# A change to a kernel

A Trainium2 kernel in raw Bass. Each change is traced through the code before it is run; then its result is given, and at the end why.

## The inputs

From the reference program:

~~~python
D_MODEL = 2048
BATCH = 1
SEQ = 256
DEPTH = 2
CHUNK = 64
QBLOCK = 128
N_MIXERS = 2
N_SB_LAYERS = (DEPTH + 1) // 2
N_ML_LAYERS = DEPTH // 2
EPS = 1e-6
SB_HEADS = 16
SB_HEAD_DIM = D_MODEL // SB_HEADS
SB_WIDTH = SB_HEADS * SB_HEAD_DIM
ML_HEADS = 8
ML_QK_DIM = (D_MODEL // 2) // ML_HEADS
ML_V_DIM = D_MODEL // ML_HEADS
ML_QK_WIDTH = ML_HEADS * ML_QK_DIM
ML_V_WIDTH = ML_HEADS * ML_V_DIM
ML_IN_WIDTH = 2 * ML_QK_WIDTH + 2 * ML_V_WIDTH + 2 * ML_HEADS
N_GROUPS = 4
EXPERTS_PER_GROUP = 8
N_EXPERTS = N_GROUPS * EXPERTS_PER_GROUP
TOP_K = 2
EXPERT_FF = D_MODEL // 8
kernel_name = "hybrid_stickbreaking_mlstm_hmoe"
_drawn_inputs = setup_inputs
def setup_inputs(seed: int = 0) -> dict:
    key = jax.random.key(seed)
    ks = jax.random.split(key, 20)
    f32 = jnp.float32
    nrm = lambda k, shape, scale: jax.random.normal(k, shape, f32) * scale
    x = nrm(ks[0], (BATCH, SEQ, D_MODEL), 1.0)
    norm_mix = 1.0 + nrm(ks[1], (DEPTH, D_MODEL), 0.01)
    norm_ffn = 1.0 + nrm(ks[2], (DEPTH, D_MODEL), 0.01)
    norm_final = 1.0 + nrm(ks[3], (D_MODEL,), 0.01)
    sb_w_in = nrm(ks[4], (N_SB_LAYERS, D_MODEL, 3 * SB_WIDTH), D_MODEL ** -0.5)
    sb_w_out = nrm(ks[5], (N_SB_LAYERS, SB_WIDTH, D_MODEL), SB_WIDTH ** -0.5)
    ml_w_in = nrm(ks[6], (N_ML_LAYERS, D_MODEL, ML_IN_WIDTH), D_MODEL ** -0.5)
    ml_b_i = nrm(ks[7], (N_ML_LAYERS, ML_HEADS), 0.1)
    ml_b_f = jnp.linspace(3.0, 6.0, ML_HEADS, dtype=f32)[None, :] + nrm(ks[8], (N_ML_LAYERS, ML_HEADS), 0.1)
    ml_g_head = 1.0 + nrm(ks[9], (N_ML_LAYERS, ML_V_WIDTH), 0.01)
    ml_w_out = nrm(ks[10], (N_ML_LAYERS, ML_V_WIDTH, D_MODEL), ML_V_WIDTH ** -0.5)
    moe_w_group = nrm(ks[11], (DEPTH, D_MODEL, N_GROUPS), D_MODEL ** -0.5)
    moe_b_group = nrm(ks[12], (DEPTH, N_GROUPS), 0.01)
    moe_w_expert = nrm(ks[13], (DEPTH, D_MODEL, N_EXPERTS), D_MODEL ** -0.5)
    moe_b_expert = nrm(ks[14], (DEPTH, N_EXPERTS), 0.01)
    moe_w1 = nrm(ks[15], (DEPTH, N_EXPERTS, D_MODEL, EXPERT_FF), D_MODEL ** -0.5)
    moe_w3 = nrm(ks[16], (DEPTH, N_EXPERTS, D_MODEL, EXPERT_FF), D_MODEL ** -0.5)
    moe_w2 = nrm(ks[17], (DEPTH, N_EXPERTS, EXPERT_FF, D_MODEL), EXPERT_FF ** -0.5)
    return {"x": x, "norm_mix": norm_mix, "norm_ffn": norm_ffn, "norm_final": norm_final,
            "sb_w_in": sb_w_in, "sb_w_out": sb_w_out,
            "ml_w_in": ml_w_in, "ml_b_i": ml_b_i, "ml_b_f": ml_b_f, "ml_g_head": ml_g_head,
            "ml_w_out": ml_w_out,
            "moe_w_group": moe_w_group, "moe_b_group": moe_b_group,
            "moe_w_expert": moe_w_expert, "moe_b_expert": moe_b_expert,
            "moe_w1": moe_w1, "moe_w3": moe_w3, "moe_w2": moe_w2}
def setup_inputs(seed=0):
    import zlib
    import numpy as np
    out = dict(_drawn_inputs(seed))
    spreads = {}
    factors = {'norm_final': 34.599,
     'ml_b_i': 64.0,
     'ml_g_head': 13.208,
     'moe_b_group': 2.768,
     'moe_b_expert': 2.706}
    for name, (base, spread) in spreads.items():
        noise = np.random.default_rng([zlib.crc32(name.encode()), seed]).standard_normal(out[name].shape)
        drawn = base * np.exp(spread * noise) if base else spread * noise
        out[name] = __import__('jax').numpy.asarray(drawn.astype(out[name].dtype))
    for name, factor in factors.items():
        out[name] = (out[name] * factor).astype(out[name].dtype)
    return out
~~~

## The kernel

This version passes the check below. Parts that the changes do not touch are left out, as marked.

~~~python
from contextlib import ExitStack
import numpy as np
import concourse.bass as bass
from concourse import mybir
F32 = mybir.dt.float32
F32R = mybir.dt.float32r
I32 = mybir.dt.int32
ALU = mybir.AluOpType
ACT = mybir.ActivationFunctionType
AX = mybir.AxisListType.X
P = 128
D = 2048
T = 256
TB = T // P
KT = D // P
EPS = 1e-6
SB_HEADS, SB_DH = 16, 128
# ... lines 18 to 20 left out
FF = D // 8
# ... lines 22 to 25 left out
HILO = 3
SLOT = 2048
# ... lines 28 to 30 left out
CSLOT = 4
TRI = 384
CLAMP = 40.0
SBG = 4
MLG = 2
NGROUP = 4
GATE_M = 5 * ML_HEADS
# ... lines 38 to 41 left out
BANKS = ["T0", "T1", "A0", "A1", "G0", "G1", "S0", "S1"]
ARENA = 5920
# ... lines 44 to 50 left out
MIX_SLOTS = 12 * NGROUP + 16
# ... lines 52 to 55 left out
            (38, "suffix", 2), (42, "suffix", 3), (50, "out", 2), (54, "out", 3)]
FIRST_STEPS = [(1 + n, "squares", n) for n in range(8)] + [(13, "rstd", 0), (27, "row", 0)]
ROUTER_STEPS = [(66, "turn", 0), (74, "turn", 1), (82, "logits", 0), (90, "logits", 1), (104, "turn", 2),
# ... lines 59 to 64 stand in the diff
def schedule(steps, slots, ends, scale=1.0, more=(), split_from=2):
    found = [(8 * (j - 2), 0, "split", j) for j in range(split_from, slots)]
    found += [(int(at * scale), 1 + n / 100, name, k) for n, (at, name, k) in enumerate(steps)]
    found += [(at, 0.5, "chunk", c) for c, at in enumerate(ends)]
    found += [(at, 2, name, k) for at, name, k in more]
    return [(at, name, k) for at, _, name, k in sorted(found)]
TURN_BANKS = (("T0", "T1", "A0", "A1", "S0", "S1", "T0", "T1"), ("T0", "T1", "A0", "A1", "T0", "T1", "S0", "S1"))
GROUP_ENDS = (32, 64, 96)
FIRST_X_ENDS = (40, 64, 96)
# ... lines 74 to 82 stand in the diff
    first = {}
    def phase(name, **n):
        first[name] = dict(total)
        for k, v in n.items():
            for b in BANKS:
                if b == k or b[0] == k:
                    total[b] += v
    phase("scales", S=1)
    for layer in (0, 1):
        phase(("norm_mix", layer), T=2, A=1, S=1)
# ... lines 93 to 99 stand in the diff
        phase(("gather", layer), G=2)
        phase(("moe", layer), G=5 * NQUAD - 2, A=2 * NQUAD, T=2 * NQUAD, S=4 * NQUAD)
    return first
def build(nc, x_in, norm_mix, norm_ffn, norm_final, sb_w_in, sb_w_out, ml_w_in, ml_b_i, ml_b_f,
          ml_g_head, ml_w_out, moe_w_group, moe_b_group, moe_w_expert, moe_b_expert,
          moe_w1, moe_w3, moe_w2, out):
    first_use = bank_uses()
    ctx = ExitStack()
    with ctx:
        place = [(nc.sbuf_base + 63) // 64 * 64]
        def at(name, offset, shape, dt=F32):
            return nc.alloc_sbuf_tensor_at(name, shape, dt, offset=offset)
        def sb(name, shape, dt=F32):
            size = 4 * int(np.prod(shape[1:]))
            offset = place[0]
            place[0] += (size + 63) // 64 * 64
            return at(name, offset, shape, dt)
        def sem(name):
            return ctx.enter_context(nc.semaphore(name))
        KB = 1024
        x = sb("x", [P, TB, D])
        expert_scale = sb("expert_scale", [P, 2, KT])
        scales = sb("scales", [P, 5, KT])
        ident = sb("ident", [P, P])
        before = sb("before", [P, P])
        ones = sb("ones", [P, P])
        fold = sb("fold", [P, CAP])
        iota = sb("iota", [P, CAP])
        thresholds = sb("thresholds", [1, T // CAP - 1])
        router_w = sb("router_w", [P, KT, ROUTER])
        router_b = sb("router_b", [P, ROUTER])
        gate_hi = sb("gate_hi", [P, KT * 2 * ML_HEADS], F32R)
        gate_lo = sb("gate_lo", [P, KT * 2 * ML_HEADS], F32R)
        gate_b = sb("gate_b", [ML_HEADS, 2])
        sumsq_c = sb("sumsq_c", [P, TB, XC])
        sumsq = sb("sumsq", [P, TB])
        mean_eps = sb("mean_eps", [P, TB])
        rstd = sb("rstd", [P, TB])
        neg_rstd = sb("neg_rstd", [P, TB])
        newton = sb("newton", [P, TB])
        extra_f = sb("extra_f", [1, 1])
        extra_i = sb("extra_i", [1, 1], I32)
        count_max = sb("count_max", [1, 1])
        count_lt = sb("count_lt", [1, T // CAP - 1])
        rows_at = place[0]
# ... lines 145 to 152 stand in the diff
        place[0] += (RING - 1) * 8 * KB
        ring = at("ring", ring_at, [P, RING, SLOT])
        last_scale = ring[:, 12, :]
        w_hi = at("w_hi", ring_at + 3 * 8 * KB, [P, HILO, SLOT], F32R)
        w_lo = at("w_lo", ring_at + 6 * 8 * KB, [P, HILO, SLOT], F32R)
        o_lo = at("o_lo", ring_at + 9 * 8 * KB, [P, KT, T], F32R)
        arena_three = at("arena_three", ring_at + 11 * 8 * KB, [P, 4096])
        arena = sb("arena", [P, ARENA])
        turned_slots = at("turned_slots", turned_at, [P, PLACES - RING, SLOT])
# ... lines 162 to 166 left out
        class Region:
            def __init__(self, whole):
                self.whole, self.at = whole, 0
            def __call__(self, *shape):
                n = int(np.prod(shape))
                view = self.whole[:, self.at:self.at + n]
                self.at += n
                assert self.at <= self.whole.shape[1], self.at
# ... lines 175 to 177 left out
        rstd_row = arena[:, ARENA - T:]
# ... lines 179 to 181 left out
        qT, kT = r(SBG, T), r(SBG, T)
# ... lines 183 to 197 left out
        qkT = r(MLG, 2, T)
# ... lines 199 to 201 left out
        r.at = at_rows + 7 * T
# ... lines 203 to 205 left out
        r.at = at_rows
# ... lines 207 to 219 left out
        r.at = SLOT + KT * P + 2 * COLS
# ... lines 221 to 228 left out
        psum = {b: ctx.enter_context(nc.psum_tensor(f"psum_{b}", [P, 512], F32)) for b in BANKS}
        filled = {b: sem(f"filled_{b}") for b in BANKS}
        emptied = {b: sem(f"emptied_{b}") for b in BANKS}
# ... lines 232 to 236 left out
        split_read = sem("split_read")
# ... lines 238 to 270 left out
        gate_log = sem("gate_log")
        gate_rows = sem("gate_rows")
        gate_exp = sem("gate_exp")
# ... lines 274 to 279 stand in the diff
        gated_ready = sem("gated_ready")
        group_shift = sem("group_shift")
        group_exp = sem("group_exp")
# ... lines 283 to 291 left out
        over = [{n: sem(f"over_{n}_{layer}") for n in (
            "slots", "rows_filled", "rows", "spread_filled", "spread", "w_loaded", "w_used", "acc",
            "turned", "exp", "hid", "y", "scattered", "done")} for layer in (0, 1)]
        out_ready = sem("out_ready")
        out_stored = sem("out_stored")
        block = ctx.enter_context(nc.Block())
# ... lines 298 to 308 stand in the diff
        def value_chunk(layer):
# ... lines 310 to 316 stand in the diff
            return bank, chunk_filled(layer, i, c, b), psum[bank][:, :], v_raw[:, b, :]
        def mix_slot(layer, i, j):
            return i * 12 + (layer * MIX_SLOTS + j)
        def slot_place(j):
            return (j + 2) % RAW
        def split_was_read(layer, i, j):
            if j < 0:
                i, j = i - 1, j + 12
            if isinstance(i, int) and i == NGROUP:
                c, n = OUT_ORDER[j]
# ... lines 327 to 336 stand in the diff
            former = layer * -(-(MIX_SLOTS - j % RAW) // RAW)
            act.wait_ge(raw_loaded[j % RAW], i * (16 * 12 // RAW) + 16 * (former + j // RAW + 1))
            if not (isinstance(i, int) and i == 0 and j < HILO):
                act.wait_ge(*split_was_read(layer, i, j - HILO))
            act.copy(w_hi[:, slot_place(j), :], ring[:, slot_place(j), :]).then_inc(hi_made, 1)
        def split_lo(dve, layer, i, j):
            dve.wait_ge(hi_made, mix_slot(layer, i, j) + 1)
            dve.tensor_tensor(w_lo[:, slot_place(j), :], ring[:, slot_place(j), :], w_hi[:, slot_place(j), :].bitcast(F32),
                              ALU.subtract).then_inc(lo_made, 1)
        def half_slot(tensor, j, half):
            return tensor[:, slot_place(j), half * (SLOT // 2):(half + 1) * (SLOT // 2)]
        def half_lo(eng, j, half):
            return eng.tensor_tensor(half_slot(w_lo, j, half), half_slot(ring, j, half),
                                     half_slot(w_hi, j, half).bitcast(F32), ALU.subtract)
        def first_slot_hi(act, half):
            act.wait_ge(raw_loaded[0] if half else first_half_loaded, 16)
            act.copy(half_slot(w_hi, 0, half), half_slot(ring, 0, half)).then_inc(hi_made if half else first_half_hi, 1)
# ... lines 354 to 356 left out
        def overflow_passes(eng, layer, expert, after=None):
# ... lines 358 to 377 left out
        def w13_tile(i, q, k):
            j = 4 * q + 2 * (k // 8)
            one, three = places_of(i)[j], places_of(i)[j + 1]
# ... lines 381 to 387 left out
        def _(sp_eng):
            def mix_stream(layer, i, slots=range(12)):
                w = (ml_w_in if layer else sb_w_in)[0].rearrange("(k p) n -> p k n", p=P)
                for j in slots:
# ... lines 392 to 396 left out
                    if layer and c == 0:
                        part, k8 = j // 2, 8 * (j % 2)
                        dst = ring[:, slot_place(j), :].rearrange("p (k n) -> p k n", k=8)
                        src = w[:, k8:k8 + 8, bass.ds(i * FF + part * ML_HEADS * ML_DQ, FF)]
                    else:
                        dst = ring[:, slot_place(j), :].rearrange("p (k n) -> p k n", k=4)
                        src = w[:, k0:k0 + 4, bass.ds(i * COLS + c * D, COLS)]
                    sp_eng.dma_start(dst, src).then_inc(raw_loaded[j % RAW], 16)
            def out_stream(layer):
                w = (ml_w_out if layer else sb_w_out)[0].rearrange("(k p) n -> p k n", p=P)
                for j, (c, n) in enumerate(OUT_ORDER):
                    sp_eng.wait_ge(lo_made, mix_slot(layer, NGROUP, j) + (1 - RAW))
# ... lines 409 to 412 left out
                    if j in AT_ATTENDED:
                        sp_eng.wait_ge(filled["T1"], first_use["mix", layer]["T1"] + (3 if layer else 2) * NGROUP)
# ... lines 415 to 421 left out
            def moe_load(layer, i, j):
                n = places_of(i)[j]
                dst = place_view(n)
# ... lines 425 to 428 left out
                elif isinstance(i, int) and i == NQUAD - 1 and j >= 5 * QUAD:
                    dc, k0 = 2 + (j - 5 * QUAD) // 2, 2 * (i * QUAD + 2 * (j % 2))
                    dst = dst[:, 0, :].rearrange("p (k n) -> p k n", k=4)
                    src = moe_w2[layer].rearrange("e (k p) n -> p (e k) n", p=P)[:, k0:k0 + 4, dc * COLS:(dc + 1) * COLS]
                else:
# ... lines 434 to 436 left out
                    dst = dst.rearrange("p s (k n) -> p s k n", k=2)
                sp_eng.dma_start(dst, src).then_inc(slot_loaded[n], 16)
            def first_two_quads(layer):
# ... lines 440 to 443 left out
                for m, j in enumerate((8, 9, 16)):
                    sp_eng.wait_ge(lo_made, mix_slot(layer, NGROUP, last + m) + 1)
                    load(0, j)
                for m, j in enumerate((12, 6, 10)):
                    sp_eng.wait_ge(*split_was_read(layer, NGROUP, last + m))
# ... lines 449 to 534 left out
        def _(pool):
# ... lines 536 to 597 left out
            for hd in range(ML_HEADS):
                pool.wait_ge(decay_exp, hd + 1)
                keep_causal(diagonals(decay[:, hd, :]), False).then_inc(decay_masked, 1)
            pool.wait_ge(filled["G1"], first_use["moe", 1]["G1"] + 10)
            pool.dma_start(last_scale[:, :], norm_final.partition_broadcast(P)).then_inc(last_scale_loaded, 16)
        @block.tensor
        def _(pe):
            def claim(b, n):
                if not (isinstance(n, int) and n == 0):
                    pe.wait_ge(emptied[b], n)
            def mm(dst, lhsT, rhs, start, stop):
                return pe.matmul(dst, lhsT, rhs, start=start, stop=stop, skip_group_check=True)
# ... lines 610 to 615 left out
            def turn_x(layer, units):
                for u in units:
                    if layer == 0:
                        pe.wait_ge(x_loaded[u // 2], 16)
                    if layer:
                        for b in range(TB):
                            pe.wait_ge(emptied[f"S{b}"], first_use["moe", 0][f"S{b}"] + 4 * (NQUAD - 1) + u // 2 + 1)
# ... lines 623 to 637 left out
            def router_step(layer, step, c):
                base = first_use["norm_ffn", layer]
                if step == "turn one":
# ... lines 641 to 647 left out
                    last.then_inc(filled[f"A{b}"], 1)
                    return
                if step == "logits one":
                    b = c
                    pe.wait_ge(emptied[f"A{b}"], base[f"A{b}"] + XC)
# ... lines 653 to 665 left out
                else:
# ... lines 667 to 669 left out
                    for n in range(2):
                        pe.wait_ge(emptied[f"A{n}"], base[f"A{n}"] + c + 1)
# ... lines 672 to 675 left out
            def gates_logits():
# ... lines 677 to 679 left out
                dst = psum["T0"][0:GATE_M, 0:T]
# ... lines 681 to 687 left out
            def gates_turn():
# ... lines 689 to 691 left out
                claim("T1", base["T1"])
# ... lines 693 to 698 left out
            def gates_spread(hd):
                bank = ("A0", "A1")[hd % 2]
                if hd == 0:
                    pe.wait_ge(ones_set, 1)
                claim(bank, first_use["gates", 1][bank] + hd // 2)
                mm(psum[bank][:, 0:T], selector[:, hd, :], g_m, True, True).then_inc(filled[bank], 1)
            def three(dst, rows, b, k, w, first, last_one):
                hi, lo = rows
                t = slice(b * P, (b + 1) * P)
                mm(dst, hi[:, k, t], w_hi[:, w[0], w[1]], first, False)
                mm(dst, hi[:, k, t], w_lo[:, w[0], w[1]], False, False)
                return mm(dst, lo[:, k, t], w_hi[:, w[0], w[1]], False, last_one)
            def three_turned(dst, k, w, first, last_one):
                mm(dst, w_hi[:, w[0], w[1]], xT_hi[:, k, :], first, False)
                mm(dst, w_hi[:, w[0], w[1]], xT_lo[:, k, :], False, False)
                return mm(dst, w_lo[:, w[0], w[1]], xT_hi[:, k, :], False, last_one)
            def project(layer, i, event):
                base = first_use["mix", layer]
                for j in range(12):
# ... lines 718 to 725 stand in the diff
                        pe.wait_ge(lo_made, mix_slot(layer, i, j) + 1)
                    if layer and c == 0:
# ... lines 728 to 745 stand in the diff
                            order = [(2 * n + m, kk) for kk0 in (0, 2) for n in range(2) for kk in (kk0, kk0 + 1)
                                     for m in range(2)]
                        for hd, kk in order:
                            k = (j % 4) * 4 + kk
                            if isinstance(i, int) and i == 0 and j == 1 and kk == 0 and hd % 2 == 0:
                                turn_x(layer, (4, 5) if hd == 0 else (6, 7))
                            if hd % 2 == 0:
                                if kk == 0:
                                    begin(hd // 2)
                                if isinstance(i, int) and i == 0 and c == 0 and hd == 0 and kk % 2 == 0:
                                    wait_turned(layer, (k // 2,))
# ... lines 757 to 763 stand in the diff
                            if k == KT - 1 and hd % 2 == 1:
                                last.then_inc(filled[bank], 1)
                    else:
                        for b in range(TB):
                            begin(b)
# ... lines 769 to 785 stand in the diff
                if step == "score":
                    if k == 0:
                        wait_chunk(0, g, 0)
                        wait_chunk(0, g, 1)
                    claim(a, g * 2 + base[a] + k // 2)
                    mm(psum[a][:, 0:T], kT[:, k, 0:P], qT[:, k, :], True, False)
                    mm(psum[a][:, T:TRI], kT[:, k, P:T], qT[:, k, P:T], False, True).then_inc(filled[a], 1)
# ... lines 793 to 798 left out
                if step == "out":
# ... lines 800 to 802 left out
                    claim(t, g * 2 + base[t] + k // 2)
                    v = v_raw[:, :, k * SB_DH:(k + 1) * SB_DH]
                    mm(psum[t][:, 0:T], v[:, 0, :], prob[:, k % 2, 0:T], True, False)
                    mm(psum[t][:, P:T], v[:, 1, :], prob[:, k % 2, T:TRI], False, True).then_inc(filled[t], 1)
            def ml_step(g, step, k):
                base = first_use["mix", 1]
# ... lines 809 to 815 stand in the diff
                    mm(psum[a][:, T:TRI], kk[:, P:T], q[:, P:T], False, True).then_inc(filled[a], 1)
                if step == "num":
                    if k == 0:
                        wait_chunk(1, g, 1)
                    pe.wait_ge(weights_ready, g * MLG + k + 1)
                    claim("T0", g * 3 + base["T0"] + k)
                    claim("T1", g * 3 + base["T1"] + k)
# ... lines 823 to 826 left out
                if step == "join":
                    pe.wait_ge(gated_ready, g * MLG + k + 1)
                    claim(t, g * 3 + base[t] + 2)
# ... lines 830 to 834 left out
            def mix(layer):
                step = ml_step if layer else sb_step
                def first_group(m):
                    for at_, name, k in SCHEDULES[layer, "first"]:
                        if at_ == m:
                            if name == "row":
                                rstd_rows(layer)
                            elif name == "gates":
                                gates_logits()
                            elif name == "columns":
# ... lines 845 to 859 left out
            def project_out(layer, event):
                base = first_use["out", layer]
                for j, (c, n) in enumerate(OUT_ORDER):
                    banks = [f"{'GS'[c % 2]}{b}" for b in range(TB)]
# ... lines 864 to 866 left out
                    if j in (0, 6):
                        for t in ("T0", "T1"):
                            per = 3 if layer else 2
                            pe.wait_ge(emptied[t], first_use["mix", layer][t] + per * (NGROUP if j else NGROUP - 1))
                    pe.wait_ge(lo_made, mix_slot(layer, NGROUP, j) + 1)
# ... lines 872 to 874 left out
                    for m, (kk, b) in enumerate(order):
# ... lines 876 to 879 left out
                        if k == KT - 1:
                            last.then_inc(filled[banks[b]], 1)
                    if n != 3:
                        last.then_inc(split_read, 1)
# ... lines 884 to 925 left out
            def quad(layer, i, more):
# ... lines 927 to 934 left out
                def turn_gated():
                    pe.wait_ge(disp_gated, i + (layer * NQUAD + 1))
                    for b in range(TB):
                        claim(f"G{b}", i * 5 + base[f"G{b}"])
                        pe.transpose(psum[f"G{b}"][:, 0:P], disp_g[:, b, :], ident[:, :]).then_inc(filled[f"G{b}"], 1)
                def up(q, half):
# ... lines 941 to 945 left out
                    if half:
                        last.then_inc(filled[f"A{q % 2}"], 1)
# ... lines 948 to 958 left out
                else:
                    for b in range(2):
                        pe.wait_ge(emptied[f"G{b}"], i * 5 + base[f"G{b}"])
# ... lines 962 to 1017 left out
            def first_rows(layer, half):
# ... lines 1019 to 1024 left out
                for b in range(2):
                    pe.wait_ge(emptied[f"G{b}"], base[f"G{b}"] + half + 1)
# ... lines 1027 to 1033 left out
            def overflow(layer):
# ... lines 1035 to 1071 left out
                overflow_passes(pe, layer, expert, lambda: pe.wait_ge(o["done"], 1))
# ... lines 1073 to 1086 left out
        def _(act):
# ... lines 1088 to 1117 left out
            def take_values(layer, i):
                if isinstance(i, int) and i == 0:
                    act.wait_ge(rstd_ready, 2 * layer + 1)
                bank, full, src, dst = value_parts(layer, i, 0)
                act.wait_ge(*full)
                act.activation(dst, src, ACT.Copy, scale=rstd[:, 0:1]).then_inc(emptied[bank], 1)
# ... lines 1124 to 1126 left out
            def sb_group(kind, g, i):
                base = first_use["mix", 0]
                for _, step, k in SCHEDULES[0, kind]:
# ... lines 1130 to 1146 left out
                    if step == "chunk" and kind == "first" and k == 2:
# ... lines 1148 to 1158 left out
                    if step == "out":
                        act.wait_ge(filled[t], g * 2 + (base[t] + k // 2 + 1))
                        act.copy(o_hi[:, bass.ds(g * SBG + k, 1), :], psum[t][:, 0:T].unsqueeze(1)).then_inc(out_hi_made, 1)
            def ml_group(kind, g, i):
                base = first_use["mix", 1]
                for _, step, k in SCHEDULES[1, kind]:
# ... lines 1165 to 1173 left out
                    if step == "turn one" and k == 0:
                        last_chunk(1)
                    if step == "chunk" and kind != "out" and k == 1:
# ... lines 1177 to 1183 stand in the diff
                    if step == "chunk" and kind == "out" and k < XC - 1:
                        chunk_squares(1, k)
                    if step == "gates":
# ... lines 1187 to 1189 left out
                    if step == "num":
                        act.wait_ge(head_squares, g * MLG + k + 1)
# ... lines 1192 to 1194 left out
                    if step == "join":
                        act.wait_ge(filled[t], g * 3 + (base[t] + 3))
                        for n in range(2):
                            at_ = bass.ds((g * MLG + k) * 2 + n, 1)
                            act.activation(o_hi[:, at_, :], psum[t][:, n * T:(n + 1) * T].unsqueeze(1), ACT.Copy,
                                           scale=scales[:, 4, at_]).then_inc(out_hi_made, 1)
            def chunk_squares(layer, c):
                for b in range(TB):
                    bank = f"{'GS'[c % 2]}{b}"
# ... lines 1204 to 1207 left out
            def last_chunk(layer):
                c = XC - 1
                for b in range(TB):
                    bank = f"{'GS'[c % 2]}{b}"
# ... lines 1212 to 1248 left out
            def gates_decay(hd):
# ... lines 1250 to 1252 left out
                act.wait_ge(filled[a], first_use["gates", 1][a] + hd // 2 + 1)
# ... lines 1254 to 1257 left out
            def experts(layer):
# ... lines 1259 to 1270 left out
                def quad(i, more):
# ... lines 1272 to 1283 left out
                    for dc in range(4):
# ... lines 1285 to 1296 left out
                        else:
                            for c in {1: (0, 1), 2: (2,), 3: (3,)}.get(dc, ()):
                                for b in range(TB):
                                    act.wait_ge(emptied[f"S{b}"], base[f"S{b}"] + 4 * (NQUAD - 1) + c + 1)
# ... lines 1301 to 1305 left out
            def overflow(layer):
                o = over[layer]
                def expert(k, e):
                    act.wait_ge(o["spread_filled"], k + 1)
                    act.copy(spread[0:CAP, :, :].rearrange("p b t -> p (b t)"), psum["G1"][0:CAP, 0:T]).then_inc(o["spread"], 1)
# ... lines 1311 to 1318 left out
            for layer in (0, 1):
                group = ml_group if layer else sb_group
# ... lines 1321 to 1329 left out
        def _(dve):
# ... lines 1331 to 1384 left out
            def take_row(layer):
                dve.wait_ge(filled["T1"], first_use["row", layer]["T1"] + 1)
                dve.tensor_copy(rstd_row, psum["T1"][:, 0:T]).then_inc(emptied["T1"], 1)
                dve.drain()
            def times_row(dst, bank, scale):
                src = psum[bank][:, :].rearrange("p (n t) -> p n t", n=2)
                row = rstd_row.unsqueeze(1).to_broadcast([P, 2, T])
                if scale == 1.0:
                    op = dve.tensor_tensor(dst, src, row, ALU.mult)
                else:
                    op = dve.scalar_tensor_tensor(out=dst, in0=src, scalar=scale, in1=row, op0=ALU.mult, op1=ALU.mult)
                op.then_inc(emptied[bank], 1)
            def take_chunk(layer, i, c):
                if c == value_chunk(layer):
# ... lines 1399 to 1409 stand in the diff
                                  scales[:, 2 + layer, :].unsqueeze(2).to_broadcast([P, KT, ROUTER]), ALU.mult)
                dve.drain().then_inc(router_scaled, 1)
            def common_step(layer, kind, step, k, i):
                if step == "split":
                    split_lo(dve, layer, i, k)
                if step == "chunk":
# ... lines 1416 to 1418 left out
                        add_chunk(layer, k)
                    else:
# ... lines 1421 to 1426 stand in the diff
                if step == "row":
                    take_row(layer)
# ... lines 1429 to 1436 left out
            def refine(r_, v_, t_):
# ... lines 1438 to 1441 left out
                dve.tensor_scalar(t_, t_, -0.5, 1.5, ALU.mult, ALU.add)
# ... lines 1443 to 1445 left out
            def sb_group(kind, g, i):
                base = first_use["mix", 0]
                for _, step, k in SCHEDULES[0, kind]:
                    t, a = f"T{k % 2}", f"A{k % 2}"
                    common_step(0, kind, step, k, i)
                    if step == "chunk":
                        if kind == "first" and k == 2:
# ... lines 1453 to 1465 left out
                    if step == "out":
                        dve.wait_ge(out_hi_made, g * SBG + k + 1)
                        at_ = bass.ds(g * SBG + k, 1)
                        dve.tensor_tensor(o_lo[:, at_, :], psum[t][:, 0:T].unsqueeze(1), o_hi[:, at_, :].bitcast(F32),
                                          ALU.subtract).then_inc(emptied[t], 1)
            def ml_group(kind, g, i):
                base = first_use["mix", 1]
                for _, step, k in SCHEDULES[1, kind]:
                    t, a = f"T{k % 2}", f"A{k % 2}"
# ... lines 1475 to 1480 left out
                        continue
                    hd = g * MLG + k
# ... lines 1483 to 1489 stand in the diff
                        dve.reciprocal(sig, sig)
                        dve.drain()
                    if step == "score":
                        dve.wait_ge(filled[a], g + (base[a] + 1))
                        dve.wait_ge(decay_masked, ML_HEADS)
                        dve.scalar_tensor_tensor(out=weights[:, k, :].unsqueeze(1), in0=psum[a][:, 0:TRI].unsqueeze(1),
                                                 scalar=ML_DQ ** -0.5, in1=decay[:, bass.ds(hd, 1), :],
                                                 op0=ALU.mult, op1=ALU.mult).then_inc(emptied[a], 1)
                        dve.drain().then_inc(weights_ready, 1)
                    if step == "num":
# ... lines 1500 to 1507 left out
                        dve.tensor_tensor(den.unsqueeze(2), den.unsqueeze(2), m_col[:, :, bass.ds(hd, 1)], ALU.max)
# ... lines 1509 to 1516 left out
                        for b in range(TB):
                            dve.tensor_tensor_reduce(gated[:, k, b, :], hs[:, b, :], hs[:, b, :], 1.0, 0.0,
                                                     ALU.mult, ALU.add, ssq[:, b:b + 1])
# ... lines 1520 to 1522 left out
                    if step == "gate":
                        dve.wait_ge(head_seed, g * MLG + k + 1)
# ... lines 1525 to 1530 left out
                    if step == "join":
                        dve.wait_ge(out_hi_made, SB_HEADS + g * (2 * MLG) + (2 * k + 2))
# ... lines 1533 to 1572 left out
            def add_chunk(layer, c):
                for b in range(TB):
# ... lines 1575 to 1577 left out
                    dve.tensor_tensor(xs, xs, psum[bank][:, :], ALU.add).then_inc(emptied[bank], 1)
# ... lines 1579 to 1586 left out
            def route(layer):
# ... lines 1588 to 1634 left out
                dve.tensor_reduce(dm, dm4, AX, ALU.add).then_inc(top2_gap, 1)
# ... lines 1636 to 1671 left out
            def experts(layer):
# ... lines 1673 to 1679 left out
                def quad(i, more):
# ... lines 1681 to 1692 left out
                    def silu(q):
                        t = f"T{q % 2}"
                        dve.wait_ge(silu_exp, i * QUAD + (layer * EXPERTS + q + 1))
                        dve.tensor_scalar(sg, ex, 1.0, None, ALU.add).then_inc(exp_taken, 1)
# ... lines 1697 to 1716 left out
                    for dc in range(4):
                        for b in range(TB):
# ... lines 1719 to 1721 left out
                            dve.tensor_tensor(xs, xs, psum[s][:, :], ALU.add).then_inc(emptied[s], 1)
# ... lines 1723 to 1743 left out
            def overflow(layer):
                o = over[layer]
                dve.sem_inc(o["w_used"], 1)
                def expert(k, e):
                    for b in range(TB):
                        at = posm[:, b, bass.ds(e, 1)]
# ... lines 1750 to 1778 left out
                def after():
                    dve.drain().then_inc(o["done"], 1)
# ... lines 1781 to 1785 left out
            for layer in (0, 1):
                group = ml_group if layer else sb_group
# ... lines 1788 to 1820 left out
~~~

## The check

Each version is built for the chip and then run in the instruction-level simulator with its race detector on. The run must end, and the outputs must be finite and agree with the reference within bounds. A version can fail by a data race, a semaphore race, a deadlock, NaN or inf, wrong values, a read of memory that it has not written, or a refusal by the build. The simulator fills memory that was never written with NaN and refuses most reads of bytes that still belong to an earlier tile.

## Change 1, to the kernel above

~~~diff
--- before.py
+++ after.py
@@ -59,6 +59,7 @@
                 (114, "logits", 2), (126, "turn one", 0), (129, "logits one", 0), (130, "turn one", 1), (131, "logits one", 1)]
 ML_STEPS = [(0, "score", 0), (4, "sigmoid", 0), (8, "score", 1), (12, "num", 0), (20, "gate", 0),
             (27, "num", 1), (29, "sigmoid", 1), (36, "gate", 1), (39, "join", 0), (54, "join", 1)]
+QUERY_STEPS = [(17, "query", 0)]
 GATE_STEPS = (FIRST_STEPS + [(34, "gates", 0), (54, "columns", 0)] + [(66 + 3 * n, "spread", n) for n in range(8)])
 FIRST_X_STEPS = ([(9 + n if n < XC else 17 + n - XC, "squares", n) for n in range(8)]
                  + [(21, "rstd", 0), (38, "row", 0)])
@@ -74,9 +75,9 @@
 OUT_ENDS = (56, 64, 96, 128)
 SCHEDULES = {}
 for _layer, _steps in ((0, SB_STEPS), (1, ML_STEPS)):
-    SCHEDULES[_layer, "first"] = (schedule(GATE_STEPS, 14, GROUP_ENDS) if _layer else
+    SCHEDULES[_layer, "first"] = (schedule(GATE_STEPS + QUERY_STEPS, 14, GROUP_ENDS) if _layer else
                                   schedule(FIRST_X_STEPS, 14, FIRST_X_ENDS, split_from=3))
-    SCHEDULES[_layer, "group"] = schedule(_steps, 14, GROUP_ENDS)
+    SCHEDULES[_layer, "group"] = schedule(_steps + (QUERY_STEPS if _layer else []), 14, GROUP_ENDS)
     SCHEDULES[_layer, "out"] = schedule(_steps, 16, OUT_ENDS, 0.75, ROUTER_STEPS)
 def bank_uses():
     total = {b: 0 for b in BANKS}
@@ -93,7 +94,7 @@
         phase(("row", layer), T1=1)
         if layer:
             phase(("gates", layer), T=1, A=ML_HEADS // 2)
-        phase(("mix", layer), G=2 * NGROUP, S=NGROUP, T=(3 if layer else 2) * NGROUP, A=(1 if layer else 2) * NGROUP)
+        phase(("mix", layer), G=2 * NGROUP, S=(2 if layer else 1) * NGROUP, T=(3 if layer else 2) * NGROUP, A=(1 if layer else 2) * NGROUP)
         phase(("out", layer), G=2, S=2)
         phase(("norm_ffn", layer), A=XC, T0=1)
         phase(("route", layer), G0=1, S0=1)
@@ -145,8 +146,8 @@
         h = sb("h", [P, TB, D])
         o_hi = at("o_hi", rows_at, [P, KT, T], F32R)
         turned_at = place[0]
-        xT_hi = sb("xT_hi", [P, KT, T], F32R)
-        xT_lo = sb("xT_lo", [P, KT, T], F32R)
+        xT_pair = sb("xT_pair", [P, 2, KT, T], F32R)
+        xT_hi, xT_lo = xT_pair[:, 0], xT_pair[:, 1]
         xT = at("xT", turned_at, [P, KT, T])
         arena_two = at("arena_two", turned_at + 24 * KB, [P, 2048])
         ring_at = place[0]
@@ -274,6 +275,7 @@
         decay_exp = sem("decay_exp")
         decay_masked = sem("decay_masked")
         ones_set = sem("ones_set")
+        query_key_ready = sem("query_key_ready")
         weights_ready = sem("weights_ready")
         head_squares = sem("head_squares")
         head_seed = sem("head_seed")
@@ -298,11 +300,16 @@
         def turned_bank(layer, u):
             order = TURN_BANKS[layer]
             return order[u], first_use["norm_mix", layer][order[u]] + order[:u].count(order[u])
-        def group_bank(c, b):
-            return f"{'GSG'[c]}{b}"
+        def group_bank(layer, c, b):
+            return f"{('GSG', 'SGS')[layer][c]}{b}"
+        def chunk_use(layer, i, c, b):
+            if layer:
+                return i * 2 + (first_use["mix", 1][group_bank(1, c, b)] + (c > 0))
+            return i * (1 if c == 1 else 2) + (first_use["mix", 0][group_bank(0, c, b)] + c // 2)
         def chunk_filled(layer, i, c, b):
-            bank = group_bank(c, b)
-            return filled[bank], i * (1 if c == 1 else 2) + (first_use["mix", layer][bank] + c // 2 + 1)
+            return filled[group_bank(layer, c, b)], chunk_use(layer, i, c, b) + 1
+        def query_use(i, hd):
+            return i * 2 + first_use["mix", 1][f"G{hd}"]
         def out_filled(layer, c, b):
             bank = f"{'GS'[c % 2]}{b}"
             return filled[bank], first_use["out", layer][bank] + c // 2 + 1
@@ -310,7 +317,7 @@
             return 1 if layer else 2
         def value_parts(layer, i, b):
             c = value_chunk(layer)
-            bank = group_bank(c, b)
+            bank = group_bank(layer, c, b)
             if layer:
                 return (bank, chunk_filled(layer, i, c, b), psum[bank][:, :].rearrange("p (h n) -> p h n", h=MLG),
                         v_one[:, b, :, 0:ML_DV])
@@ -327,10 +334,14 @@
                 if n == 3:
                     return out_filled(layer, c, 1)
                 done = sum(1 for _, m in OUT_ORDER[:j + 1] if m < 3)
-                return split_read, layer * (9 * NGROUP + 12) + 9 * NGROUP + done
+                return split_read, layer * (9 * NGROUP + 12) + (8 if layer else 9) * NGROUP + done
             c = j // 4
             if j % 4 == 3:
                 return chunk_filled(layer, i, c, 1)
+            if layer and j == 1:
+                return filled["G1"], query_use(i, 1) + 1
+            if layer:
+                return split_read, i * 8 + (9 * NGROUP + 12 + 3 * c + j % 4 + 1 - (j > 1))
             return split_read, i * 9 + (layer * (9 * NGROUP + 12) + 3 * c + j % 4 + 1)
         def split_hi(act, layer, i, j):
             n = mix_slot(layer, i, j)
@@ -718,8 +729,7 @@
                     c = j // CSLOT
                     def begin(n):
                         if j % CSLOT == 0:
-                            bank = group_bank(c, n)
-                            claim(bank, i * (1 if c == 1 else 2) + (base[bank] + c // 2))
+                            claim(group_bank(layer, c, n), chunk_use(layer, i, c, n))
                     if layer == 0 and isinstance(i, int) and i == 0 and j == 0:
                         pe.wait_ge(first_half_lo, 1)
                     else:
@@ -728,18 +738,21 @@
                         for hd in range(MLG):
                             if isinstance(i, int) and i == 0 and j == 0 and hd == 1:
                                 turn_x(layer, (6, 7))
-                            begin(hd)
+                            bank = f"{'GS'[j // 2]}{hd}"
+                            if j % 2 == 0:
+                                claim(bank, chunk_use(1, i, 0, hd) if j else query_use(i, hd))
                             for kk in range(8):
                                 k = (j % 2) * 8 + kk
                                 if isinstance(i, int) and i == 0 and j < 2 and hd == 0 and kk % 2 == 0:
                                     wait_turned(layer, (k // 2,))
                                 if kk % 2 == 0:
                                     event(8 * j + 4 * hd + kk // 2)
-                                last = three_turned(psum[f"G{hd}"][:, (j // 2) * T:(j // 2 + 1) * T], k,
-                                                    (slot_place(j), slice(kk * FF + hd * P, kk * FF + (hd + 1) * P)),
-                                                    k == 0, k == KT - 1)
-                                if k == KT - 1 and j == 3:
-                                    last.then_inc(filled[f"G{hd}"], 1)
+                                part = slice(kk * FF + hd * P, kk * FF + (hd + 1) * P)
+                                mm(psum[bank][:, :].rearrange("p (n t) -> p n t", n=2), w_hi[:, slot_place(j), part],
+                                   xT_pair[:, :, k, :], k == 0, False)
+                                last = mm(psum[bank][:, 0:T], w_lo[:, slot_place(j), part], xT_hi[:, k, :], False, k == KT - 1)
+                                if k == KT - 1:
+                                    last.then_inc(filled[bank], 1)
                     elif layer == 0 and c < 2:
                         order = [(2 * n + m, kk) for n in range(2) for kk in range(4) for m in range(2)]
                         if isinstance(i, int) and i == 0 and j == 0:
@@ -757,7 +770,7 @@
                                     if j == 0 and kk == 2:
                                         pe.wait_ge(lo_made, 1)
                                 event(8 * j + 4 * (hd // 2) + kk)
-                            bank = group_bank(c, hd // 2)
+                            bank = group_bank(0, c, hd // 2)
                             last = three_turned(psum[bank][:, (hd % 2) * T:(hd % 2 + 1) * T], k,
                                                 (slot_place(j), slice(kk * COLS + hd * P, kk * COLS + (hd + 1) * P)),
                                                 k == 0 and hd % 2 == 0, k == KT - 1)
@@ -769,17 +782,15 @@
                             for kk in range(4):
                                 k = (j % 4) * 4 + kk
                                 event(8 * j + 4 * b + kk)
-                                last = three(psum[group_bank(c, b)][:, :], (xT_hi, xT_lo), b, k,
+                                last = three(psum[group_bank(layer, c, b)][:, :], (xT_hi, xT_lo), b, k,
                                              (slot_place(j), slice(kk * COLS, (kk + 1) * COLS)), k == 0, k == KT - 1)
                                 if k == KT - 1:
-                                    last.then_inc(filled[group_bank(c, b)], 1)
-                    if j % CSLOT != 3:
+                                    last.then_inc(filled[group_bank(layer, c, b)], 1)
+                    if j % CSLOT != 3 and not (layer and j == 1):
                         last.then_inc(split_read, 1)
             def wait_chunk(layer, i, c):
-                base = first_use["mix", layer]
                 for b in range(TB):
-                    bank = group_bank(c, b)
-                    pe.wait_ge(emptied[bank], i * (1 if c == 1 else 2) + (base[bank] + c // 2 + 1))
+                    pe.wait_ge(emptied[group_bank(layer, c, b)], chunk_use(layer, i, c, b) + 1)
             def sb_step(g, step, k):
                 base = first_use["mix", 0]
                 t, a = f"T{k % 2}", f"A{k % 2}"
@@ -809,7 +820,7 @@
                 t, a = f"T{k}", f"A{k}"
                 if step == "score":
                     if k == 0:
-                        wait_chunk(1, g, 0)
+                        pe.wait_ge(query_key_ready, g * MLG + MLG)
                     claim(a, g + base[a])
                     q, kk = qkT[:, k, 0, :], qkT[:, k, 1, :]
                     mm(psum[a][:, 0:T], kk[:, 0:P], q, True, False)
@@ -1177,7 +1188,7 @@
                         take_values(1, i)
                     if step == "chunk" and kind != "out" and k == 2:
                         for b in range(TB):
-                            bank = group_bank(2, b)
+                            bank = group_bank(1, 2, b)
                             act.wait_ge(*chunk_filled(1, i, 2, b))
                             act.activation(o_exp[:, b, :], psum[bank][:, :], ACT.Exp, scale=neg_rstd[:, b:b + 1]
                                            ).then_inc(emptied[bank], 1)
@@ -1399,11 +1410,26 @@
                     bank, full, src, dst = value_parts(layer, i, 1)
                     dve.wait_ge(*full)
                     dve.tensor_scalar(dst, src, rstd[:, 1:2], None, ALU.mult).then_inc(emptied[bank], 1)
-                elif c < 2:
+                elif layer and c == 0:
+                    sum_halves(1, [chunk_filled(1, i, 0, n) for n in range(MLG)], "S")
+                    for n in range(MLG):
+                        dve.tensor_tensor(qkT[:, n, :, :], qkT[:, n, :, :], rstd_row.unsqueeze(1).to_broadcast([P, 2, T]), ALU.mult)
+                    dve.drain().then_inc(query_key_ready, MLG)
+                elif layer == 0 and c < 2:
                     for n in range(TB):
-                        dve.wait_ge(*chunk_filled(layer, i, c, n))
-                        dst = qkT[:, n, :, :] if layer else (qT, kT)[c][:, 2 * n:2 * n + 2, :]
-                        times_row(dst, group_bank(c, n), SB_DH ** -0.5 if layer == 0 and c == 0 else 1.0)
+                        dve.wait_ge(*chunk_filled(0, i, c, n))
+                        times_row((qT, kT)[c][:, 2 * n:2 * n + 2, :], group_bank(0, c, n), SB_DH ** -0.5 if c == 0 else 1.0)
+            def sum_halves(m, ready, banks):
+                for n in range(MLG):
+                    dve.wait_ge(*ready[n])
+                    dve.tensor_copy(qkT[:, n, m, :], psum[f"{banks}{n}"][:, T:2 * T])
+                dve.drain()
+                for n in range(MLG):
+                    bank = f"{banks}{n}"
+                    dve.tensor_tensor(qkT[:, n, m, :], qkT[:, n, m, :], psum[bank][:, 0:T], ALU.add).then_inc(emptied[bank], 1)
+                dve.drain()
+            def take_query(i):
+                sum_halves(0, [(filled[f"G{n}"], query_use(i, n) + 1) for n in range(MLG)], "G")
             def scale_router(layer):
                 dve.wait_ge(small_loaded[layer], 16 * (LAYER_LOADS if layer else SMALL_LOADS))
                 dve.tensor_tensor(router_w[:, :, :], router_w[:, :, :],
@@ -1421,6 +1447,8 @@
                         take_chunk(layer, i, k)
                     if kind == "first" and k == 2:
                         scale_router(layer)
+                if step == "query":
+                    take_query(i)
                 if step == "rstd":
                     make_rstd(2 * layer)
                     make_diag()
@@ -1483,7 +1511,7 @@
                     if step == "sigmoid":
                         if k == 0:
                             for b in range(TB):
-                                dve.wait_ge(emptied[f"G{b}"], g * 2 + (base[f"G{b}"] + 2))
+                                dve.wait_ge(emptied[f"S{b}"], g * 2 + (base[f"S{b}"] + 2))
                         sig = o_exp[:, :, k * ML_DV:(k + 1) * ML_DV]
                         dve.tensor_scalar(sig, sig, 1.0, None, ALU.add)
                         dve.drain()
~~~

### Trace

1. The hunks in order.
   - `QUERY_STEPS` puts ("query", 0) at 17 into layer 1's "first" and "group" schedules, not "out".
   - `bank_uses`: layer 1's mix S goes from 4 to 8.
   - `xT_pair` replaces two tensors; `xT_hi` and `xT_lo` become views.
   - New semaphore `query_key_ready`.
   - `group_bank(layer,...)`, `chunk_use`, `query_use`: layer 1 uses S, G, S for c = 0, 1, 2, with the query in G.
   - `split_was_read`: eight increments per group in layer 1, and slot 1 tracked by `filled["G1"]`.
   - `project`: query to G, key to S, with a 512-column matmul over `xT_pair`.
   - `wait_chunk`, and the score wait.
   - ACT's bank name for the gate chunk.
   - DVE: `sum_halves`, `take_query`, the scaling of `qkT`, the "query" dispatch, and the sigmoid wait on S.

2. Memory. Each old tensor took 4·16·256 = 16384 bytes, a multiple of 64. `xT_pair` takes 32768 at the same start, so hi stays at 0, lo at 16384, and `ring_at` is unmoved. `xT = at("xT", turned_at...)` and `arena_two` overlay the same bytes as before. No space grows.

3. Is the new matmul legal? The output is `psum[bank]` seen as [P,2,256], 512 fp32, one 2 KiB bank. The moving operand `xT_pair[:, :, k, :]` is [P,2,256], F32R, with its later dims stepping inside the partition. The stationary operand is `w_hi[..., part]`, 128 columns of F32R. The Trainium skill's PSUM page allows 512 output columns per matmul. The k = 0 matmul starts the whole bank; the second adds into columns 0..255. At k = 15 only the lower half gets stop=True, and that page says last_mm has no observable effect. Per k, the lower half gets hi·xhi + lo·xhi and the upper gets hi·xlo: the same three products as `three_turned`. Both halves are written before any read.

4. Bank counts. Let g0 and s0 be the first uses of G and S in layer 1's mix.
   - i = 0: query G claims g0; key S claims s0; value G claims g0+1; gate S claims s0+1.
   - i = 1: g0+2, s0+2, g0+3, s0+3.
   - i = 3: g0+6, s0+6, g0+7, s0+7.

   Totals are 8 and 8, as `G=2 * NGROUP` and `S=(2 if layer else 1) * NGROUP` say. Layer 0 gives `i*(1 if c==1 else 2) + base + c//2`, unchanged. Turn units 6 and 7 of layer 1 use S0 and S1, and the claim at s0 waits for them.

5. Do the `filled` increments match? At j = 1, k = 15 increments G0 then G1; at j = 3, S0 then S1. `query_use + 1` and `chunk_use(1,i,0,n) + 1` name those values. Each filled increment rides on the bank's last matmul, and matmuls complete in program order by the TensorE page.

6. Does `split_read` agree? Layer 0 makes 9·4 + 12 = 48. Layer 1 increments at j = 0,2,4,5,6,8,9,10, and the formula gives 49,50,51,52,53,54,55,56 for i = 0: for j = 10, 48+6+2+1-1 = 56. i = 3 ends at 80. The out base is 48 + 32 = 80, so its first is 81. For j < 0 with i = 1, j = 9 of group 0 gives 55, correct. Slot 1 is last read by hd = 1 at j = 1, the matmul that increments G1; slot 3 likewise by S1. No slot is freed early.

7. Does DVE overwrite `qkT` while PE scores the previous group? "score" sits at 0 and 8 and DVE waits `filled[a]` for both A banks before reaching 17. Those fills come from PE's last reads of query and key for each head. The query write at 17 and key write at 32 therefore follow the reads. In the other direction PE waits `query_key_ready >= g*MLG + MLG`: 2, 4, 6, 8, against one increment of 2 per group from the final drain. No wait of the first group is satisfied by another increment.

8. DVE hazards. `tensor_copy` writes an upper half into `qkT`; `dve.drain()` precedes the add that reads it; another drain precedes the scaling; a third carries the increment. The add has one PSUM input and one SBUF input, respecting the PSUM page's limit of one. `emptied` is attached to that add, after the copy from the same bank, and a drain lies between. The scaling reads `rstd_row`, taken at 27 and drained, before the chunk at 32. The query sum at 17 needs no row. Both parts are scaled once, as `times_row` with 1.0 did.

9. Deadlock? PE reaches the end of j = 1 after event 15. It needs slots 0 and 1 and steps at 0, 8, 12, all served by DVE before 17. DVE's split 4 at 16 needs ACT, which needs G1's query fill, also before event 16. PE's value claim at event 32 needs the query emptied at 17; the gate claim at 64 needs the key emptied at 32; the next key claim at 16 needs the old gate emptied by ACT at 96. No cycle. In the first group, row at 27 needs the diagonal from 13, which precedes the query.

10. Value and sigmoid. `value_parts` gives G with fill i·2+g0+2, taken by ACT for b = 0 and DVE for b = 1. `wait_chunk(1,g,1)` waits emptied at the same value. ACT writes `o_exp` from S and increments `emptied` to g·2+s0+2, exactly the new sigmoid wait. Score no longer uses `wait_chunk(1,g,0)`, and its replacement is stronger, since it follows the scaling.

11. Does the earlier first write of `qkT` meet another tenant of the arena? Squares are consumed before rstd at 13. The diagonal that `make_diag()` writes is read by PE at 27, and its location is among the omitted lines, as is the chain around `continue` in DVE's `ml_group`. Nothing printed places the diagonal on `qkT`. "sigmoid" and "gate" already pass through `ml_step` on PE and `ml_group` on ACT and match no branch, so an extra name matching no branch is plausible there.

12. Is `then_inc(query_key_ready, MLG)` allowed? The Trainium skill's overview says compute semaphores increment by 1. That leaves a small doubt about 2 on a drain, though as arithmetic the wait values are consistent. Instruction operands otherwise raise no refusal.

13. Weighing: banks, semaphore totals, slot reuse and products all agree. The riskiest new access is the early write of `qkT` at 17, closed against score reads by DVE's `dve.wait_ge(filled[a], g + (base[a] + 1))`. The remaining doubts are the unseen diagonal placement and the increment of 2. The forecast is a pass.

Verdict before the run: it passes the check (chance of passing: 79 in 100).

### Result

The version passed the check. It also gave the right result on a Trainium2 chip.

## Why change 1 passed

A near version read memory that it had not written, or went out of bounds:

~~~text
RuntimeError: Attempt to read data for sbuf tensor xT_pair_77 (id: 34) accessed memory that's potentially conflicting with
  - xT_hi_75 (line 112, 
~~~

From that version to this one:

~~~diff
--- before.py
+++ after.py
@@ -147,7 +147,6 @@
         o_hi = at("o_hi", rows_at, [P, KT, T], F32R)
         turned_at = place[0]
-        xT_hi = sb("xT_hi", [P, KT, T], F32R)
-        xT_lo = sb("xT_lo", [P, KT, T], F32R)
-        xT_pair = at("xT_pair", turned_at, [P, 2, KT, T], F32R)
+        xT_pair = sb("xT_pair", [P, 2, KT, T], F32R)
+        xT_hi, xT_lo = xT_pair[:, 0], xT_pair[:, 1]
         xT = at("xT", turned_at, [P, KT, T])
         arena_two = at("arena_two", turned_at + 24 * KB, [P, 2048])
~~~

The easiest place to break was the moving operand `xT_pair[:, :, k, :]`, which spans hi and lo bytes that other instructions write through the names `xT_hi` and `xT_lo`. The line that keeps it right is `xT_hi, xT_lo = xT_pair[:, 0], xT_pair[:, 1]`: both names are views of one allocation, so every write through them is a write of `xT_pair`.

The near version kept two `sb` tensors and laid `at("xT_pair", turned_at, [P, 2, KT, T], F32R)` over them. The addresses were equal, since each old tensor takes 4·16·256 = 16384 bytes, but the tensors were three. Its message says a read of `xT_pair_77` "accessed memory that's potentially conflicting with" `xT_hi_75`; the printed part stops there. The reader is likely the new 512-column matmul. The deciding rule comes from the message: the simulator refuses most reads under one tensor's name of bytes last written under another's.

The other risks close in the code. Layer 1 uses G and S eight times each. `split_read` gains 8 per group, from 48 to 80. DVE waits for both score banks before it writes `qkT` at 17, and PE waits `query_key_ready` for 2, 4, 6, 8.

The trace in hindsight. The forecast was right. Steps 4, 6, 7 and 9 carry the pass: 8 uses of each bank, the `split_read` values 49 to 56 and base 80, the `filled[a]` wait before step 17, and no cycle all recount.

Step 2 is the gap. It compared 32768 bytes with twice 16384 and found that `ring_at` stays, which held for the near version too. It did not ask under which name the hi and lo bytes are written before `xT_pair` is read, and that alone separates the two versions.

Step 11 rested on left-out lines for the diagonal's place and the step dispatch; the result settles both as harmless for the check. Step 12's doubt about an increment of 2 on a drain is settled too: it built, passed, and gave the right result on the chip.

To carry over. When a change reads two adjacent SBUF tensors through one wider operand, check that the wider tensor is the allocation and the old names are views of it. Equal addresses through a second `at(...)` tensor were refused here.
